# A change to a kernel

A Trainium2 kernel in Tile for eight cores. Each change is traced through the code before it is run; then its result is given, and at the end why.

## The inputs

From the reference program:

~~~python
D_MODEL = 1024
BATCH = 1
SEQ = 2048
DEPTH = 1
CHUNK = 64
EPS = 1e-6
HG_WIDTH = D_MODEL // 2
HG_DK = 128
HG_DV = 128
HG_HEADS = HG_WIDTH // HG_DK
RW_WIDTH = D_MODEL - HG_WIDTH
RW_HEAD = 64
RW_HEADS = RW_WIDTH // RW_HEAD
RW_DECAY_LORA = 64
RW_A_LORA = 64
RW_GATE_LORA = 128
RW_GN_EPS = 64e-5
HG_COLS = 4 * HG_WIDTH
RW_COLS = 3 * RW_WIDTH + RW_DECAY_LORA + RW_A_LORA + RW_GATE_LORA
IN_COLS = HG_COLS + RW_COLS
D_FF = ((8 * D_MODEL // 3 + 255) // 256) * 256
kernel_name = 'hymba_hgrn2_rwkv7_hybrid_block'
_drawn_inputs = setup_float32
def setup_float32(seed: int = 0) -> dict:
    key = jax.random.key(0)
    ks = jax.random.split(key, 24)
    f32 = jnp.float32
    nrm = lambda k, shape, s: jax.random.normal(k, shape, f32) * s
    return {
        'x': jax.random.normal(ks[0], (BATCH, SEQ, D_MODEL), f32),
        'norm1_w': 1.0 + nrm(ks[1], (DEPTH, D_MODEL), 0.05),
        'w_in': nrm(ks[2], (DEPTH, D_MODEL, IN_COLS), D_MODEL ** -0.5),
        'hg_lower_bounds': nrm(ks[3], (DEPTH + 1, HG_WIDTH), 0.1),
        'hg_norm_w': 1.0 + nrm(ks[4], (DEPTH, HG_WIDTH), 0.05),
        'rw_mix': jax.random.uniform(ks[5], (DEPTH, RW_COLS), f32),
        'rw_w0': jax.random.uniform(ks[6], (DEPTH, RW_WIDTH), f32, -5.0, -0.5),
        'rw_w2': nrm(ks[7], (DEPTH, RW_DECAY_LORA, RW_WIDTH), 0.1 * RW_DECAY_LORA ** -0.5),
        'rw_a0': nrm(ks[8], (DEPTH, RW_WIDTH), 0.5),
        'rw_a2': nrm(ks[9], (DEPTH, RW_A_LORA, RW_WIDTH), 0.5 * RW_A_LORA ** -0.5),
        'rw_g2': nrm(ks[10], (DEPTH, RW_GATE_LORA, RW_WIDTH), RW_GATE_LORA ** -0.5),
        'rw_k_k': 0.85 + nrm(ks[11], (DEPTH, RW_WIDTH), 0.05),
        'rw_k_a': 1.0 + nrm(ks[12], (DEPTH, RW_WIDTH), 0.05),
        'rw_r_k': nrm(ks[13], (DEPTH, RW_HEADS, RW_HEAD), 0.1),
        'rw_ln_w': 1.0 + nrm(ks[14], (DEPTH, RW_WIDTH), 0.05),
        'rw_ln_b': nrm(ks[15], (DEPTH, RW_WIDTH), 0.02),
        'w_out': nrm(ks[16], (DEPTH, D_MODEL, D_MODEL), D_MODEL ** -0.5),
        'norm2_w': 1.0 + nrm(ks[17], (DEPTH, D_MODEL), 0.05),
        'ffn_w1': nrm(ks[18], (DEPTH, D_MODEL, D_FF), D_MODEL ** -0.5),
        'ffn_w3': nrm(ks[19], (DEPTH, D_MODEL, D_FF), D_MODEL ** -0.5),
        'ffn_w2': nrm(ks[20], (DEPTH, D_FF, D_MODEL), D_FF ** -0.5),
        'final_norm_w': 1.0 + nrm(ks[21], (D_MODEL,), 0.05),
    }
def setup_float32(seed=0):
    import zlib
    import numpy as np
    out = dict(_drawn_inputs(seed))
    spreads = {}
    factors = {'hg_lower_bounds': 8.0,
     'hg_norm_w': 2.844,
     'rw_w2': 8.0,
     'rw_k_k': 3.921,
     'rw_k_a': 2.761,
     'rw_ln_w': 3.086,
     'rw_ln_b': 7.759,
     'norm2_w': 2.686}
    for name, (base, spread) in spreads.items():
        noise = np.random.default_rng([zlib.crc32(name.encode()), seed]).standard_normal(out[name].shape)
        drawn = base * np.exp(spread * noise) if base else spread * noise
        out[name] = __import__('jax').numpy.asarray(drawn.astype(out[name].dtype))
    for name, factor in factors.items():
        out[name] = (out[name] * factor).astype(out[name].dtype)
    return out
def setup_inputs():
    return {k: jnp.asarray(v).astype(jnp.bfloat16) for k, v in setup_float32(0).items()}
~~~

## The kernel

This version passes the check below. Parts that the changes do not touch are left out, as marked.

~~~python
import itertools
import math
import ml_dtypes
import numpy as np
import concourse.bass as bass
from concourse import mybir
from concourse.libnrt import PhysicalAddress, get_dma_mask_from_physical, logical_to_physical_core_id
AF = mybir.ActivationFunctionType
OP = mybir.AluOpType
BF = mybir.dt.bfloat16
F32 = mybir.dt.float32
P = 128
GROUPS = [list(range(8))]
C0 = math.exp(-0.5)
EPS = 1e-6
GN_EPS = 64e-5
def input_shard_spec():
    return {}
def _consts():
    i = np.arange(P)
    eye = np.eye(P)
    blk = (i[:, None] // 64 == i[None, :] // 64).astype(np.float64)
    cols = [eye, blk, eye - blk / 64, blk / 64, np.full((P, P), 1 / 128.0)]
    s, t = (i % 64)[:, None], np.arange(64)[None, :]
    cols += [-(t > s).astype(np.float64), (t >= s).astype(np.float64)]
    cols.append((s == t).astype(np.float64))
    for b in (1, 2, 4, 8, 16, 32):
        cols.append((((t // b) % 2 == 1) & (s // b == t // b - 1)).astype(np.float64))
    return np.concatenate(cols, axis=1).astype(ml_dtypes.bfloat16)
def _select():
    sel = np.zeros((8, 16, 2))
    for c in range(8):
        if c > 0:
            sel[c, c - 1, 0] = 1
        sel[c, 7 + c, 1] = 1
    return sel.astype(ml_dtypes.bfloat16)
def kernel(tc, ins, outs):
    nc = tc.nc
    V, A, G, T = nc.vector, nc.scalar, nc.gpsimd, nc.tensor
# ... lines 40 to 43 left out
    NCON = _consts().shape[1]
    const = tc.alloc_tile_pool(name="const", bufs=1)
    wst = tc.alloc_tile_pool(name="wst", bufs=4)
    main = tc.alloc_tile_pool(name="main", bufs=1)
    segp = tc.alloc_tile_pool(name="segp", bufs=2)
    tmp = tc.alloc_tile_pool(name="tmp", bufs=2)
    psa = tc.alloc_tile_pool(name="psa", bufs=3, space=bass.MemoryType.PSUM)
    psb = tc.alloc_tile_pool(name="psb", bufs=2, space=bass.MemoryType.PSUM)
    def behind(a, b):
        tc.add_manual_dep(a.ins, b.ins.name, mybir.DependencyInfo(mybir.DependencyClass.NoSync, mybir.DependencyReason.DATA), reason="order")
    phase = dict(pre=None, insts=[], ln=False)
    def act(out_, in_, func, **kw):
        i = A.activation(out_, in_, func, **kw)
        if func not in (AF.Square, AF.Identity):
            if phase["pre"] is not None:
                behind(i, phase["pre"])
            phase["insts"].append(i)
        return i
    def table(name):
        p = A.preload_act_table_set(name)
        if phase["pre"] is not None:
            behind(p, phase["pre"])
        for i in phase["insts"]:
            behind(p, i)
        phase.update(pre=p, insts=[], ln="log" in name)
    def pa(s, shape, dt=F32, name="pa"):
        return psa.tile(shape, dt, tag=f"a{s}", name=name)
    def pb(shape, dt=F32, name="pb"):
        return psb.tile(shape, dt, tag="b", name=name)
    x = ins["x"][0]
    xs = [main.tile([P, 1024], BF, name=f"x{s}") for s in range(2)]
    xh = tmp.tile([16, 1024], BF, tag="k2", bufs=3, name="xh")
    con = const.tile([P, NCON], BF, name="con")
    sel = const.tile([16, 2], BF, name="sel")
# ... lines 78 to 89 left out
    def param_rows(tile, names, eng, off=0):
        for nm, r in names:
            ap = ins[nm]
            if nm == "rw_r_k":
                src = ap[0].rearrange("(j q) k -> j (q k)", q=2)
            elif nm == "hg_lower_bounds":
                src = ap.rearrange("l (r p) -> (l r) p", p=P)
            else:
                src = ap[0].rearrange("(r p) -> r p", p=P)
            eng.dma_start(out=tile[off:off + r, :], in_=src)
            off += r
    prow1 = const.tile([30, P], BF, name="prow1")
    prow2 = const.tile([40, P], BF, name="prow2")
# ... lines 103 to 105 left out
    def load_win(c0, n, parts=1):
        t = wst.tile([P, 8, 512], BF, tag="w", name="wchunk")
        m = n // parts
        for i in range(parts):
            nc.sync.dma_start(out=t[:, :, i * m:(i + 1) * m], in_=w_in[:, :, c0 + i * m:c0 + (i + 1) * m])
        return t
    HGC = 2048
    w_lin = load_win(HGC + 1536, 256)
    nc.scalar.dma_start(out=con[:, P:NCON], in_=cdram[:, P:NCON])
    w_k = load_win(HGC + 512, 512, 2)
    param_rows(prow2, [("rw_ln_w", 4), ("rw_ln_b", 4), ("hg_norm_w", 4), ("hg_lower_bounds", 8)], nc.sync, 20)
    w2p = const.tile([P, 512], BF, name="w2p")
    a2p = const.tile([P, 512], BF, name="a2p")
    g2s = const.tile([P, 512], BF, name="g2s")
# ... lines 120 to 122 left out
    nhalf = const.tile([P, 1], F32, name="nhalf")
    G.memset(nhalf[:], -0.5)
    c_eps = const.tile([P, 1], F32, name="c_eps")
    G.memset(c_eps[:], EPS)
    c_gn = const.tile([P, 1], F32, name="c_gn")
    G.memset(c_gn[:], GN_EPS)
    c_ln = const.tile([P, 1], F32, name="c_ln")
    G.memset(c_ln[:], 10.0 * math.log(2.0))
    c_lh = const.tile([P, 1], F32, name="c_lh")
    G.memset(c_lh[:], math.log(0.5))
    prm = const.tile([P, 70], F32, name="prm")
    pp = pa(0, [P, 30], BF)
    T.transpose(pp[:], prow1[:], ident[0:30, 0:30])
    V.tensor_copy(prm[:, 0:30], pp[:])
    nw1, mix, a0h, w0h = prm[:, 0:8], prm[:, 8:22], prm[:, 26:30], prm[:, 22:26]
    nw2, kkw, kaw, rkw = prm[:, 30:38], prm[:, 38:42], prm[:, 42:46], prm[:, 46:50]
    lnw, lnb, hgn = prm[:, 50:54], prm[:, 54:58], prm[:, 58:62]
    omix = const.tile([P, 14], F32, name="omix")
    V.tensor_scalar(omix[:], mix, -1.0, 1.0, OP.mult, OP.add)
    V.tensor_scalar(prm[:, 22:30], prm[:, 22:30], 0.5, None, OP.mult)
    def rstd_of(src, n, name, pool=None):
        junk = (pool or tmp).tile([P, 1024], BF, tag="k2", bufs=1 if pool else 3, name="junk")
        ss = (pool or tmp).tile([P, 1], F32, tag="ss", bufs=2, name="ss")
        act(junk[0:n, :], src, AF.Square, accum_out=ss[0:n, :])
        ms = (pool or tmp).tile([P, 1], F32, tag="ms", bufs=2, name="ms")
        V.tensor_scalar(ms[0:n, :], ss[0:n, :], 1.0 / 1024, EPS, OP.mult, OP.add)
        rs = (pool or tmp).tile([P, 1], F32, tag="rs", bufs=2, name=name)
        if phase["ln"]:
            act(rs[0:n, :], ms[0:n, :], AF.Ln)
            act(rs[0:n, :], rs[0:n, :], AF.Exp, scale=-0.5)
        else:
            G.tensor_tensor(rs[0:n, :], ms[0:n, :], nhalf[0:n, :], OP.pow)
        return rs
    bc3 = lambda ap, n: ap.unsqueeze(2).to_broadcast([P, ap.shape[1], n])
    hT = main.tile([P, 8, 258], BF, name="hT")
    for s in range(2):
        rs = rstd_of(xs[s][:], P, "rs")
        xn = tmp.tile([P, 1024], BF, tag="k2", bufs=3, name="xn")
        V.tensor_scalar(xn[:], xs[s][:], rs[:], None, OP.mult)
        pt = pb([P, 8, 128], BF)
        for k in range(8):
            T.transpose(pt[:, k, :], xn[:, k * P:(k + 1) * P], ident)
        V.tensor_tensor(hT[:, :, 129 * s + 1:129 * s + 129], pt[:], bc3(nw1, 128), OP.mult)
    rs = rstd_of(xh[:], 16, "rsh")
    xhn = tmp.tile([16, 1024], BF, tag="k2", bufs=3, name="xhn")
    V.tensor_scalar(xhn[:], xh[:], rs[0:16, :], None, OP.mult)
    ph = pb([P, 8, 2])
    for k in range(8):
        T.matmul(ph[:, k, :], lhsT=xhn[:, k * P:(k + 1) * P], rhs=sel[:], start=True, stop=True)
    V.tensor_tensor(hT[:, :, 0:258:129], ph[:], bc3(nw1, 2), OP.mult)
    G.memset(w2p[64:128, :], 0.0)
    G.memset(a2p[0:64, :], 0.0)
    rs64 = const.tile([P, 1024], BF, name="rs64")
    G.memset(rs64[:], 1.0)
    G.memset(rs64[:].rearrange("p (a t) -> p a t", t=64)[:, :, 0:1], 0.0)
    last_mm, turn = [None], [0]
    def proj(w, c0, one_tag=False):
        turn[0] += 1
        ps = pb([P, 258]) if one_tag or turn[0] % 2 else pa(1, [P, 258])
        for k in range(8):
            last_mm[0] = T.matmul(ps[:], lhsT=w[:, k, c0:c0 + P], rhs=hT[:, k, :], start=k == 0, stop=k == 7)
        v = ps[:].rearrange("p (s t) -> p s t", s=2)
        return v[:, :, 1:129], v[:, :, 0:128]
    def shifted(w, c0, ct, dst):
        cur, prev = proj(w, c0)
        t1 = tmp.tile([P, 2, 128], F32, tag="f1", bufs=3, name="t1")
        act(t1[:], cur, AF.Identity, scale=omix[:, ct:ct + 1])
        V.scalar_tensor_tensor(dst, prev, mix[:, ct:ct + 1], t1[:], OP.mult, OP.add)
    big = lambda name, dt=BF: main.tile([P, 2, 4, 128], dt, name=name)
    b1 = lambda name, shape=(P, 2, 512), dt=BF: tmp.tile(list(shape), dt, tag="b2" if dt == BF else "f2", bufs=5 if dt == BF else 3, name=name)
    flat = lambda t: t.rearrange("p s j t -> p (s j t)")
    cn = lambda t: t.rearrange("p s j (n t) -> p (s j n) t", n=2)
    sgf, kf, qf, gn = big("sgf", F32), big("kf"), big("qf"), big("gn")
    vhg = main.tile([P, 2, 512], BF, name="vhg")
    sgm, aT, gT = big("sgm", F32), big("aT"), big("gT")
    kT, rT, vT = big("kT"), big("rT"), big("vT")
    lin = main.tile([P, 2, 128], BF, name="lin")
    l12 = tmp.tile([P, 2, 128], F32, tag="f1", bufs=3, name="l12")
    shifted(w_lin, 0, 12, l12[:])
    act(lin[0:64], l12[0:64], AF.Tanh)
    V.tensor_copy(lin[64:128], l12[64:128])
    dg = main.tile([P, 2, 128], BF, name="dg")
    l13 = tmp.tile([P, 2, 128], F32, tag="f1", bufs=3, name="l13")
    shifted(w_lin, 128, 13, l13[:])
    td = tmp.tile([P, 2, 128], F32, tag="f1", bufs=3, name="td")
    act(td[:], l13[:], AF.Tanh, scale=0.5)
    G.tensor_scalar(dg[:], td[:], 0.5, 0.5, OP.mult, OP.add)
    for j in range(4):
        ps = pb([P, 2, 2, 128])
        T.matmul(ps[:, 0], lhsT=w2p[:, j * P:(j + 1) * P], rhs=lin[:], start=True, stop=True)
        T.matmul(ps[:, 1], lhsT=a2p[:, j * P:(j + 1) * P], rhs=lin[:], start=True, stop=True)
        for k, (dst, b) in enumerate(((sgm, w0h), (aT, a0h))):
            ts = tmp.tile([P, 2, 128], F32, tag="f1", bufs=3, name="ts")
            act(ts[:], ps[:, k], AF.Tanh, scale=0.5, bias=b[:, j:j + 1])
            G.tensor_scalar(dst[:, :, j, :], ts[:], 0.5, 0.5, OP.mult, OP.add)
    def late_params():
        pp = pa(0, [P, 40], BF)
        with tc.issue_after(last_mm[0].ins):
            T.transpose(pp[:], prow2[:], ident[0:40, 0:40])
        V.tensor_copy(prm[:, 30:70], pp[:])
        V.tensor_scalar(oka[:], kaw, -1.0, 1.0, OP.mult, OP.add)
        V.tensor_sub(lb[:], prm[:, 62:66], prm[:, 66:70])
        act(lb[:], lb[:], AF.Tanh, scale=0.5)
        V.tensor_scalar(holb[:], lb[:], -0.25, 0.25, OP.mult, OP.add)
        V.tensor_scalar(hlb[:], lb[:], 0.25, 0.75, OP.mult, OP.add)
        V.tensor_scalar(hgnh[:], hgn, 0.5, None, OP.mult)
    oka, lb, holb, hlb, hgnh = (const.tile([P, 4], F32, name=n) for n in ("oka", "lb", "holb", "hlb", "hgnh"))
    def hg_proj():
        w = load_win(512, 512)
        yield
        for h in range(4):
            cur, _ = proj(w, h * P, True)
            t = tmp.tile([P, 2, 128], F32, tag="f1", bufs=3, name="sg")
            act(t[:], cur, AF.Tanh, scale=0.5)
            V.tensor_scalar(sgf[:, :, h, :], t[:], holb[:, h:h + 1], hlb[:, h:h + 1], OP.mult, OP.add)
            G.tensor_scalar(kf[:, :, h, :], sgf[:, :, h, :], -1.0, 1.0, OP.mult, OP.add)
            yield
        w = load_win(0, 512)
        for h in range(4):
            cur, _ = proj(w, h * P, True)
            t = tmp.tile([P, 2, 128], BF, tag="s1", bufs=8, name="sil")
            act(t[:], cur, AF.Tanh, scale=0.5)
            V.scalar_tensor_tensor(qf[:, :, h, :], t[:], 1.0, cur, OP.add, OP.mult)
            yield
        w = load_win(1024, 512)
        for s in range(2):
            ps = pb([P, 512])
            for k in range(8):
                T.matmul(ps[:], lhsT=hT[:, k, 129 * s + 1:129 * s + 129], rhs=w[:, k, :], start=k == 0, stop=k == 7)
            A.copy(vhg[:, s, :], ps[:])
            yield
        w = load_win(1536, 512)
        for h in range(4):
            cur, _ = proj(w, h * P, True)
            t = tmp.tile([P, 2, 128], BF, tag="s1", bufs=8, name="sil")
            act(t[:], cur, AF.Tanh, scale=0.5)
            V.scalar_tensor_tensor(gn[:, :, h, :], t[:], 1.0, cur, OP.add, OP.mult)
            G.tensor_scalar(gn[:, :, h, :], gn[:, :, h, :], hgnh[:, h:h + 1], None, OP.mult)
            yield
        for j in range(4):
            ps = pb([P, 2, 128])
            T.matmul(ps[:], lhsT=g2s[:, j * P:(j + 1) * P], rhs=dg[:], start=True, stop=True)
            A.copy(gT[:, :, j, :], ps[:])
            if j % 2:
                yield
    st = lambda name, shape, dt=BF, n=1: segp.tile(list(shape), dt, tag=name, name=name, bufs=n)
    bdsc = main.tile([P, 2, 4, 128], BF, name="bdsc")
    G.memset(bdsc[:], 0.0)
    hsnd = main.tile([P, 8, 2, 66], BF, name="hsnd")
    G.memset(hsnd[:, :, :, 65:66], 0.0)
    late = {}
    rs64f = rs64[:]
    heads = [(j, q) for j in range(4) for q in range(2)]
    H = lambda n: slice(64 * n, 64 * n + 64)
    hg = {}
    rw = [dict(), dict()]
    def hg_local():
        table("natural_log_exp_and_others")
        lf = b1("lf", (P, 2, 4, 128), F32)
        act(flat(lf[:]), flat(sgf[:]), AF.Ln)
        hb = b1("hb", (P, 2, 4, 128), F32)
        V.tensor_tensor_scan(flat(hb[:]), rs64f, flat(lf[:]), 0.0, OP.mult, OP.add)
        yield
        hbc = cn(hb[:])
# ... lines 287 to 289 left out
        fl3 = lambda t: t[:].rearrange("p s t -> p (s t)")
        act(fl3(ex), flat(hc[:]), AF.Exp, bias=c_lh[:])
        act(fl3(ex2), flat(hc[:]), AF.Exp, scale=-1.0)
        eref, elr, dec = (main.tile([P, 16], F32, name=n) for n in ("eref", "elr", "dec"))
        act(eref[:], hbc[:, :, 32], AF.Exp)
# ... lines 295 to 297 left out
        qe = main.tile([P, 2, 4, 128], BF, name="qe", tag="kT")
# ... lines 299 to 309 left out
        for s in range(2):
            ps = pb([P, 4, 64])
            for n in range(2):
                for h in range(4):
                    T.matmul(ps[H(n), h, :], lhsT=ke[:, s, h, H(n)], rhs=qe[:, s, h, H(n)], start=True, stop=True)
            for n in range(2):
                V.tensor_tensor(bdsc[H(n), s, :, H(n)], ps[H(n)], hgm[H(n)].unsqueeze(1).to_broadcast([64, 4, 64]), OP.mult)
            pst = pb([P, 4, 128], BF)
            for h in range(4):
                T.transpose(pst[:, h, :], keu[:, s, h, :], ident)
            ket = tmp.tile([P, 4, 128], BF, tag="s1", bufs=8, name="ket")
            A.copy(ket[:], pst[:])
            yield
            u0 = main.tile([P, 4, 128], BF, name=f"u0_{s}")
            for n in range(2):
                ps = pb([P, 4, 128])
                for h in range(4):
                    T.matmul(ps[:, h], lhsT=ket[H(n), h, :], rhs=vhg[H(n), s, h * P:(h + 1) * P], start=True, stop=True)
                if n == 0:
                    A.copy(u0[:], ps[:])
                else:
                    for h in range(4):
                        V.scalar_tensor_tensor(hsnd[:, 2 * h:2 * h + 2, s, 0:64], u0[:, h, :].rearrange("p (v c) -> p v c", v=2),
                                               dec[:, s * 8 + h * 2 + 1:s * 8 + h * 2 + 2], ps[:, h].rearrange("p (v c) -> p v c", v=2), OP.mult, OP.add)
                yield
            u0s.append(u0)
        eh = main.tile([P, 16], BF, name="eh")
        e2v = lambda t: t[:].rearrange("p (m n) -> p m n", n=2)
# ... lines 338 to 341 left out
        yield
        hg.update(eh=eh, qe=qe, u0=u0s)
    def a2a(dst, src):
        with tc.collective(replica_groups=GROUPS, shared_outs=[dst], sems=1) as cc:
            (sem,) = cc.sems
            inc = cc.remote_dma_broadcast_einops(dst, src, remote_sem=sem, rearrange="R P S F -> S P R F")
            cc.wait_inc(sem, inc, acquire=[dst])
    def hg_exchange():
        hrcv = late["hrcv"] = main.tile([P, 8, 2, 66], BF, name="hrcv", tag="aT")
        a2a(hrcv[:].rearrange("p c s f -> p c (s f)"), hsnd[:].rearrange("p c s f -> p c (s f)"))
    def hg_chain():
        HST = late["HST"] = main.tile([P, 8, 2, 64], BF, name="HST", tag="kf")
        hrcv = late["hrcv"]
        V.memset(HST[:, 0, 0, :], 0.0)
        for k in range(15):
            c, s, c1, s1 = k % 8, k // 8, (k + 1) % 8, (k + 1) // 8
            V.scalar_tensor_tensor(HST[:, c1, s1, :], HST[:, c, s, :], hrcv[:, c, s, 64:65], hrcv[:, c, s, 0:64], OP.mult, OP.add)
            if k % 2 == 0:
                yield
    def hg_return():
        HST, hin = late["HST"], main.tile([P, 8, 2, 64], BF, name="hin", tag="qf")
        late["hin"] = hin
        a2a(hin[:].rearrange("p c s f -> p c (s f)"), HST[:].rearrange("p c s f -> p c (s f)"))
    kraw, kp = big("kraw"), big("kp")
    ew = {}
    def rw_decay():
        cw = b1("cw", (P, 2, 4, 128), F32)
        V.tensor_tensor_scan(flat(cw[:]), rs64f, flat(sgm[:]), 0.0, OP.mult, OP.add)
        cwc = b1("cwc", (P, 2, 4, 128), F32)
        cwv = cn(cw[:])
# ... lines 372 to 375 left out
        e1, e2, e3 = (main.tile([P, 2, 4, 128], BF, name=n) for n in ("e1", "e2", "e3"))
        emid, wc = (main.tile([P, 16], BF, name=n) for n in ("emid", "wc"))
        act(flat(e1[:]), flat(cwc[:]), AF.Exp, scale=-C0)
        act(flat(e3[:]), flat(cwc[:]), AF.Exp, scale=C0)
        act(flat(e2[:]), flat(cwx[:]), AF.Exp, scale=-C0)
        act(emid[:], cwv[:, :, 31], AF.Exp, scale=-C0)
        act(wc[:], cwv[:, :, 63], AF.Exp, scale=-C0)
        dgw = main.tile([P, 2, 4, 128], BF, name="dgw")
        G.tensor_tensor(cn(dgw[:]), id64.unsqueeze(1).to_broadcast([P, 16, 64]), wc[:].unsqueeze(2).to_broadcast([P, 16, 64]), OP.mult)
        ew.update(e1=e1, e2=e2, e3=e3, emid=emid, dgw=dgw)
        yield
    def rw_keys():
        for j in range(4):
            V.tensor_scalar(kraw[:, :, j, :], kT[:, :, j, :], kkw[:, j:j + 1], None, OP.mult)
        sq = b1("sq", (P, 2, 4, 128))
        act(flat(sq[:]), flat(kraw[:]), AF.Square)
        nrm = b1("nrm", (P, 2, 512), F32)
        for s in range(2):
            ps = pa(s, [P, 512])
            T.matmul(ps[:], lhsT=jones, rhs=sq[:, s].rearrange("p j t -> p (j t)"), start=True, stop=True)
            V.tensor_scalar(nrm[:, s, :], ps[:], 1e-24, None, OP.max)
        yield
        fl3 = lambda t: t[:].rearrange("p s t -> p (s t)")
        table("natural_log_exp_and_others")
        act(fl3(nrm), fl3(nrm), AF.Ln, scale=float(2 ** 20))
        inv = b1("inv")
        act(fl3(inv), fl3(nrm), AF.Exp, scale=-0.5, bias=c_ln[:])
        table("exp_and_others")
        for j in range(4):
            V.tensor_scalar(kp[:, :, j, :], aT[:, :, j, :], kaw[:, j:j + 1], oka[:, j:j + 1], OP.mult, OP.add)
        V.tensor_tensor(flat(kp[:]), flat(kp[:]), flat(kT[:]), OP.mult)
        yield
        b16 = main.tile([P, 4, 2, 2, 512], BF, name="b16", tag="rcv")
# ... lines 409 to 425 left out
    def rw_recep():
# ... lines 427 to 433 left out
        brk = ew["brk"] = main.tile([P, 2, 4, 128], BF, name="brk", tag="kraw")
# ... lines 435 to 437 left out
        yield
    def tokmajor(s, src, dst, scale=None):
        ps = pa(s, [P, 4, 128], BF)
        for j in range(4):
            T.transpose(ps[:, j, :], src[:, j * P:(j + 1) * P], ident)
        pv = ps[:].rearrange("p j (q k) -> p (j q) k", q=2)
        if scale is None:
            A.copy(dst, pv)
        else:
            A.mul(dst, pv, scale)
    def rw_local(s):
        d = rw[s]
        arr, btk = ew["arr"][:, s], ew["btk"][:, s]
        AB, AK = st(f"AB{s}", (P, 8, 2, 64)), st(f"AK{s}", (P, 8, 2, 64))
        mbc = mask_ar.unsqueeze(1).to_broadcast([P, 4, 2, 64])
        def score(k, dst):
            for q in range(2):
                ps = pa(s, [P, 4, 2, 64])
                for j in range(4):
                    for n in range(2):
                        c = slice(j * P + 64 * n, j * P + 64 * n + 64)
                        T.matmul(ps[H(n), j], lhsT=btk[H(q), k, c], rhs=arr[H(q), :, c], start=True, stop=True)
                V.tensor_tensor(dst[:, q::2], ps[:], mbc, OP.mult)
# ... lines 461 to 465 left out
        for b in (1, 2, 4, 8, 16, 32):
            mb[b] = tmp.tile([P, 8, 64], BF, tag=f"mb{s}" if b > 1 else f"Y{s}", bufs=5 if b > 1 else 2, name="mb")
        V.tensor_tensor(mb[1][:], mt, bcl(levs[1]), OP.mult)
        Tt = tmp.tile([P, 8, 64], BF, tag=f"Tt{s}", bufs=2, name="Tt")
# ... lines 470 to 474 left out
        ps = pa(s, [P, 8, 64])
# ... lines 476 to 478 left out
        Tm = tmp.tile([P, 8, 64], BF, tag=f"Tm{s}", bufs=2, name="Tm")
# ... lines 480 to 482 left out
        for b in (2, 4, 8, 16, 32):
# ... lines 484 to 487 left out
            Y = tmp.tile([P, 8, 64], BF, tag=f"Y{s}", bufs=2, name="Y")
# ... lines 489 to 498 left out
            Ttn = tmp.tile([P, 8, 64], BF, tag=f"Tt{s}", bufs=2, name="Tt")
            A.copy(Ttn[:], ps[:])
            if b < 32:
# ... lines 502 to 505 left out
                Tmn = tmp.tile([P, 8, 64], BF, tag=f"Tm{s}", bufs=2, name="Tm")
                V.tensor_tensor(Tmn[:], ps[:], Tm[:], OP.add)
                Tm = Tmn
            Tt = Ttn
            yield
            if b == 2:
                vt, rtk = st(f"vt{s}", (P, 8, 64)), st(f"rtk{s}", (P, 8, 64))
                bht, kht = st(f"bht{s}", (P, 8, 64)), st(f"kht{s}", (P, 8, 64))
                x0 = segp.tile([P, 8, 128], BF, name="x0", tag=f"snd{s}", bufs=1)
                tokmajor(s, vT[:, s].rearrange("p j t -> p (j t)"), vt[:])
                tokmajor(s, ew["aru"][:, s, 0], x0[:, :, 0:64], -1.0)
            if b == 4:
                tokmajor(s, ew["btu"][:, s, 0], bht[:])
                ps = pa(s, [P, 8, 64])
                for h in range(8):
                    for n in range(2):
# ... lines 522 to 528 left out
        for hh in (0, 4):
            ps = pa(s, [P, 4, 128])
            for h in range(4):
                for n in range(2):
                    T.matmul(ps[H(n), h], lhsT=Tt[H(n), hh + h, :], rhs=x0[H(n), hh + h, :], start=True, stop=True)
            (A.copy if hh == 0 else V.tensor_copy)(pq[:, hh:hh + 4, :], ps[:])
        yield
        snd = segp.tile([P, 8, 192], BF, name="snd", tag=f"snd{s}", bufs=1)
        V.memset(snd[0:64, :, 128:192], 0.0)
        ps = pa(s, [P, 8, 64])
        dv = ew["dgw"][:, s].rearrange("p j (n t) -> p j n t", n=2)
        for q in range(2):
# ... lines 541 to 546 left out
        A.copy(snd[:, :, 0:64], ps[:])
        ps = pa(s, [P, 8, 64])
        for h in range(8):
            for n in range(2):
                T.matmul(ps[H(1 - n), h], lhsT=bht[H(n), h, :], rhs=pq[H(n), h, 64:128], start=True, stop=False)
                T.matmul(ps[H(1 - n), h], lhsT=kht[H(n), h, :], rhs=vt[H(n), h, :], start=False, stop=True)
        V.tensor_copy(snd[:, :, 64:128], ps[:])
        ps = pa(s, [P, 8, 64])
        for q in range(2):
            T.matmul(ps[64:128, q::2, :], lhsT=ident[:, H(q)], rhs=dv[:, :, 0, :], start=True, stop=False)
# ... lines 557 to 561 left out
        yield
        ps = pa(s, [P, 8, 64])
        for h in range(8):
            for n in range(2):
                T.matmul(ps[H(n), h], lhsT=pq[H(n), h, 0:64], rhs=AB[H(n), h, 1, :], start=True, stop=False)
                T.matmul(ps[H(n), h], lhsT=rtk[H(n), h, :], rhs=ident[H(n), H(n)], start=False, stop=True)
        rh = segp.tile([P, 8, 64], BF, name="rh", tag=f"bht{s}", bufs=1)
        A.copy(rh[:], ps[:])
        ps = pa(s, [P, 512])
        T.matmul(ps[:], lhsT=jones, rhs=ew["brk"][:, s].rearrange("p j t -> p (j t)"), start=True, stop=True)
        bv = st(f"bv{s}", (P, 4, 128))
        V.tensor_tensor(bv[:], ps[:].rearrange("p (a t) -> p a t", a=4), vT[:, s], OP.mult)
        d.update(rh=rh, bv=bv, pq=pq, AB=AB, AK=AK, vt=vt)
        yield
    ST = [main.tile([P, 9, 64], BF, name=f"ST{s}") for s in range(2)]
    def rw_exchange(s):
        rcv = st(f"rcv{s}", (P, 8, 192))
        a2a(rcv[:], rw[s]["snd"][:])
        rw[s]["rcv"] = rcv
    def rw_chain(s):
        rcv = rw[s]["rcv"]
        lo, hi = slice(0, 64), slice(64, 128)
        if s == 0:
            V.memset(ST[0][lo, 0, :], 0.0)
        pm, pn = pa(s, [P, 8, 64]), pa(s, [P, 8, 64])
        for c in range(8):
            T.matmul(pn[lo, c], lhsT=rcv[hi, c, 0:64], rhs=rcv[hi, c, 64:128], start=True, stop=True)
        for c in range(8):
            T.matmul(pm[lo, c], lhsT=rcv[hi, c, 128:192], rhs=rcv[hi, c, 0:64], start=True, stop=True)
        B2 = tmp.tile([P, 8, 64], BF, tag="s1", bufs=8, name="B2")
        V.tensor_tensor(B2[lo], pn[lo], rcv[lo, :, 64:128], OP.add)
        M2 = tmp.tile([P, 8, 64], BF, tag="s1", bufs=8, name="M2")
        A.copy(M2[lo], pm[lo])
        yield "pairs"
        if s == 1:
            V.tensor_copy(ST[1][lo, 0, :], ST[0][lo, 8, :])
        ps = pb([P, 8, 64])
        for c in range(8 if s == 0 else 7):
            T.matmul(ps[lo, c], lhsT=M2[lo, c, :], rhs=ST[s][lo, c, :], start=True, stop=True)
            V.tensor_tensor(ST[s][lo, c + 1, :], ps[lo, c], B2[lo, c, :], OP.add)
            yield
        px = pa(s, [P, 8, 64])
        for c in range(8):
            T.matmul(px[hi, c], lhsT=rcv[lo, c, 0:64], rhs=ST[s][lo, c, :], start=True, stop=True)
        V.tensor_tensor(ST[s][hi, 0:8, :], px[hi], rcv[hi, :, 64:128], OP.add)
        yield
    def rw_return(s):
        hst = segp.tile([P, 8, 64], BF, name="hst", tag=f"rtk{s}", bufs=1)
        a2a(hst[:], ST[s][:, 0:8, :])
        rw[s]["hst"] = hst
    oTs = [main.tile([P, 8, 128], BF, name=f"oT{s}", tag=f"e{s + 2}") for s in range(2)]
    fl = lambda ap: ap.rearrange("p a t -> p (a t)")
    s1 = lambda name: tmp.tile([P, 4, 128], BF, tag="s1", bufs=8, name=name)
    def hg_finish(s):
        oT = oTs[s]
        eh = hg["eh"][:].rearrange("p (s h n) -> p s h n", s=2, h=4)[:, s]
        h4 = late["hin"][:, :, s, :].rearrange("p (h v) c -> p h v c", v=2)
        sts = [s1("s0"), s1("s1")]
        for n in range(2):
            (V, G)[s].tensor_tensor(sts[n][:].rearrange("p h (v c) -> p h v c", v=2), h4, eh[:, :, n:n + 1].unsqueeze(3).to_broadcast([P, 4, 2, 64]), OP.mult)
            yield
        a0_, a1_ = sts
        po = pa(s, [P, 4, 128])
        for h in range(4):
            T.matmul(po[:, h], lhsT=vhg[:, s, h * P:(h + 1) * P], rhs=bdsc[:, s, h, :], start=True, stop=False)
            T.matmul(po[:, h, 0:64], lhsT=a0_[:, h, :], rhs=hg["qe"][:, s, h, 0:64], start=False, stop=False)
            T.matmul(po[:, h, 64:128], lhsT=hg["u0"][s][:, h, :], rhs=hg["qe"][:, s, h, 64:128], start=False, stop=False)
            T.matmul(po[:, h, 64:128], lhsT=a1_[:, h, :], rhs=hg["qe"][:, s, h, 64:128], start=False, stop=True)
        sq = s1("osq")
        act(sq[:], po[:], AF.Square)
        os_ = s1("os")
        V.tensor_tensor(os_[:], po[:], gn[:, s], OP.mult)
        yield
        pm = pa(s, [P, 512])
        T.matmul(pm[:], lhsT=hones, rhs=fl(sq[:]), start=True, stop=True)
        l1 = b1("l1", (P, 512), F32)
        act(l1[:], pm[:], AF.Ln, bias=c_eps[:])
        yield
        r1 = s1("r1")
        act(fl(r1[:]), l1[:], AF.Exp, scale=-0.5)
        yield
        V.tensor_tensor(oT[:, 0:4, :], os_[:], r1[:], OP.mult)
        yield
    def rw_gates(s):
        bv = rw[s]["bv"]
        for j in range(4):
            act(bv[:, j, :], bv[:, j, :], AF.Identity, bias=lnb[:, j:j + 1])
        G.tensor_tensor(bv[:], bv[:], gT[:, s], OP.mult)
        for j in range(4):
            A.mul(gT[:, s, j, :], gT[:, s, j, :], lnw[:, j:j + 1])
        yield
    def rw_finish(s):
        d, oT = rw[s], oTs[s]
        y = s1("y")
        for n in range(2):
            py = pa(s, [P, 4, 64])
            for h, (j, q) in enumerate(heads):
                T.matmul(py[H(q), j], lhsT=d["pq"][H(n), h, 64:128], rhs=d["AB"][H(n), h, 1, :], start=True, stop=False)
                T.matmul(py[H(q), j], lhsT=d["vt"][H(n), h, :], rhs=d["AK"][H(n), h, 1, :], start=False, stop=False)
                T.matmul(py[H(q), j], lhsT=d["hst"][H(n), h, :], rhs=d["rh"][H(n), h, :], start=False, stop=True)
            (A.copy if n == 0 else V.tensor_copy)(y[:, :, H(n)], py[:])
        yield
        pc = pa(s, [P, 512])
        T.matmul(pc[:], lhsT=cent, rhs=fl(y[:]), start=True, stop=True)
        sq2 = s1("osq2")
        act(fl(sq2[:]), pc[:], AF.Square)
        yield
        pv = pa(s, [P, 512])
        T.matmul(pv[:], lhsT=j64, rhs=fl(sq2[:]), start=True, stop=True)
        yc = s1("yc")
        V.tensor_tensor(fl(yc[:]), pc[:], gT[:, s].rearrange("p a t -> p (a t)"), OP.mult)
        l2 = b1("l2", (P, 512), F32)
        act(l2[:], pv[:], AF.Ln, bias=c_gn[:])
        yield
        r2 = s1("r2")
        act(fl(r2[:]), l2[:], AF.Exp, scale=-0.5)
        yield
        V.tensor_tensor(yc[:], yc[:], r2[:], OP.mult)
        V.tensor_tensor(oT[:, 4:8, :], yc[:], d["bv"][:], OP.add)
        yield
    def out_proj(s):
        d, oT = rw[s], oTs[s]
        x1 = main.tile([P, 1024], F32, name=f"x1_{s}", tag=("sgm", "sgf")[s])
        d["x1"] = x1
        pso = [pb([P, 512]) if s == 0 else pa(0, [P, 512]) for n in range(2)]
        for kk in (0, 4):
            for n in range(2):
                if kk == 0:
                    T.matmul(pso[n][:], lhsT=ident, rhs=xs[s][:, n * 512:(n + 1) * 512], start=True, stop=False)
                for k in range(kk, kk + 4):
                    T.matmul(pso[n][:], lhsT=oT[:, k, :], rhs=wout[n][:, k, :], start=False, stop=k == 7)
            yield
        ss2 = [tmp.tile([P, 1], F32, tag=f"ssq{n}", bufs=2, name="ssq") for n in range(2)]
        junk = tmp.tile([P, 1024], BF, tag="k2", bufs=3, name="junk")
        for n in range(2):
            act(junk[:, n * 512:(n + 1) * 512], pso[n][:], AF.Square, accum_out=ss2[n][:])
        ms = tmp.tile([P, 1], F32, tag="ms", bufs=2, name="ms")
        V.tensor_tensor(ms[:], ss2[0][:], ss2[1][:], OP.add)
        yield
        rs = tmp.tile([P, 1], F32, tag="rs", bufs=2, name="rs2")
        act(rs[:], ms[:], AF.Ln, scale=1.0 / 1024, bias=c_eps[:])
        act(rs[:], rs[:], AF.Exp, scale=-0.5)
        yield
        xn = tmp.tile([P, 1024], BF, tag="k2", bufs=3, name="xn2")
        V.tensor_scalar(xn[:, 0:512], pso[0][:], rs[:], None, OP.mult)
        act(xn[:, 512:1024], pso[1][:], AF.Identity, scale=rs[:])
        yield
        for g in range(2):
            pt = pa(s, [P, 4, 128], BF)
            for k in range(4):
                T.transpose(pt[:, k, :], xn[:, (4 * g + k) * P:(4 * g + k + 1) * P], ident)
            V.tensor_tensor(h2[:, 4 * g:4 * g + 4, s * P:(s + 1) * P], pt[:], bc3(nw2[:, 4 * g:4 * g + 4], 128), OP.mult)
        for n in range(2):
            (A.copy if n == 0 else V.tensor_copy)(x1[:, n * 512:(n + 1) * 512], pso[n][:])
        yield
    w2v = ins["ffn_w2"][0].rearrange("(f p) n -> p f n", p=P)
    w1v = ins["ffn_w1"][0].rearrange("(k p) n -> p k n", p=P)
    w3v = ins["ffn_w3"][0].rearrange("(k p) n -> p k n", p=P)
    def gather_store(cc, s, ga, fo):
        phys = lambda lg, arm: logical_to_physical_core_id(lg, arm.node_id_4, trn_type="TRN2")
        sem = cc.sems[s]
        for arm in tc.SwitchCoreId([mybir.EngineType.Pool, mybir.EngineType.SP], n=128):
            r = arm.logical % 8
            root = phys(arm.logical - r, arm)
            to = PhysicalAddress.from_phys(root)
            masks = [get_dma_mask_from_physical(phys(arm.logical - r + k, arm), root) for k in range(8)]
            cc.remote_dma(ga[:, r, :], fo[:], remote_sem=sem, pid=to.pnc, routing_id=to.rid, dma_engine_mask=masks[r])
            if r == 0:
                cc.wait_inc(sem, sum(m.bit_count() for m in masks), acquire=[ga[:]])
                nc.sync.dma_start(out=out[0, s * 1024:(s + 1) * 1024, :].rearrange("(r p) f -> p r f", p=P), in_=ga[:])
    hid = main.tile([P, 22, 256], BF, name="hid", tag="rcv")
    up = {}
    def ffn_load(f0):
        m = min(4, 22 - f0) * P
        for nm, v in (("a", w1v), ("b", w3v)):
            t = up[f0, nm] = wst.tile([P, 8, 512], BF, tag="w", name="wup")
            nc.sync.dma_start(out=t[:, :, 0:m], in_=v[:, :, f0 * P:f0 * P + m])
    def ffn_first(s):
        ps = up["ps", s] = [pb([P, 4, 128]) if s == 0 else pa(nm, [P, 4, 128]) for nm in range(2)]
        for f in range(4):
            for pt, nm in zip(ps, "ab"):
                for k in range(8):
                    T.matmul(pt[:, f], lhsT=up[0, nm][:, k, f * P:(f + 1) * P], rhs=h2[:, k, s * P:(s + 1) * P], start=k == 0, stop=k == 7)
            yield
    def ffn_first_gate(s, pool):
        p1, p3 = up["ps", s]
        sl = pool.tile([P, 4, 128], BF, tag="sl", bufs=2, name="sl")
        act(sl[:], p1[:], AF.Silu)
        V.tensor_tensor(hid[:, 0:4, s * P:(s + 1) * P], p3[:], sl[:], OP.mult)
    def ffn():
        tmp.release()
        segp.release()
        ff = tc.alloc_tile_pool(name="ff", bufs=1)
        fw = main.tile([P, 1024], BF, name="fw", tag="kp")
        ga = [ff.tile([P, 8, 1024], BF, name=f"ga{s}") for s in range(2)]
        w2s = [ff.tile([P, 4 if i < 5 else 2, 1024], BF, name=f"w2c{i}") for i in range(6)]
        ffn_load(4)
        for _ in ffn_first(1):
            pass
        for s in range(2):
            ffn_first_gate(s, ff)
        for f0 in range(4, 22, 4):
            nf = min(4, 22 - f0)
            if f0 + 4 < 22:
                ffn_load(f0 + 4)
            for g in range(0, nf, 2):
                p1, p3 = pa(0, [P, 2, 256]), pa(1, [P, 2, 256])
                for pt, wt in ((p1, up[f0, "a"]), (p3, up[f0, "b"])):
                    for f in range(2):
                        for k in range(8):
                            T.matmul(pt[:, f], lhsT=wt[:, k, (g + f) * P:(g + f + 1) * P], rhs=h2[:, k, :], start=k == 0, stop=k == 7)
                sl = ff.tile([P, 2, 256], BF, tag="sl", bufs=2, name="sl")
                act(sl[:], p1[:], AF.Silu)
                V.tensor_tensor(hid[:, f0 + g:f0 + g + 2, :], p3[:], sl[:], OP.mult)
        for f0 in range(0, 22, 4):
            nf = min(4, 22 - f0)
            nc.sync.dma_start(out=w2s[f0 // 4][:, 0:nf, :], in_=w2v[:, f0:f0 + nf, :])
        nc.sync.dma_start(out=fw[:], in_=ins["final_norm_w"][:].unsqueeze(0).to_broadcast([P, 1024]))
        with tc.collective(replica_groups=GROUPS, shared_outs=[g[:] for g in ga], sems=2) as cc:
            for s in range(2):
                x1, fo = rw[s]["x1"], ff.tile([P, 1024], BF, name="fo", tag=("fo", "k2")[s], bufs=1)
                xw = wst.tile([P, 1024], F32, name="xw", tag="w")
                ms = None
                for c in ((slice(0, 512), slice(512, 1024)), (slice(0, 512), slice(512, 768), slice(768, 1024)))[s]:
                    m = c.stop - c.start
                    pd = pa(s, [P, m], name="pd")
                    for f in range(22):
                        T.matmul(pd[:], lhsT=hid[:, f, s * P:(s + 1) * P], rhs=w2s[f // 4][:, f % 4, c], start=f == 0, stop=f == 21)
                    V.tensor_tensor(x1[:, c], x1[:, c], pd[:], OP.add)
                    junk = ff.tile([P, 512], BF, tag="junk", bufs=2, name="junk")
                    ss = ff.tile([P, 1], F32, tag="ssq", bufs=3, name="ssq")
                    act(junk[:, 0:m], x1[:, c], AF.Square, accum_out=ss[:])
                    V.tensor_tensor(xw[:, c], x1[:, c], fw[:, c], OP.mult)
                    nm = ff.tile([P, 1], F32, tag="ms", bufs=3, name="ms")
                    V.tensor_scalar(nm[:], ss[:], 1.0 / 1024, EPS if ms is None else ms[:], OP.mult, OP.add)
                    ms = nm
                rs = ff.tile([P, 1], F32, tag="rs", bufs=2, name="rs3")
                G.tensor_tensor(rs[:], ms[:], nhalf[:], OP.pow)
                V.tensor_scalar(fo[:, 0:576], xw[:, 0:576], rs[:], None, OP.mult)
                act(fo[:, 576:1024], xw[:, 576:1024], AF.Identity, scale=rs[:])
                gather_store(cc, s, ga[s], fo)
        ff.release()
    h2 = main.tile([P, 8, 256], BF, name="h2", tag="hT")
    def drain(*gens):
        gens = list(gens)
        while gens:
            for g in list(gens):
                if next(g, "end") == "end":
                    gens.remove(g)
    def step(g, n=1):
        for _ in range(n):
            if next(g, "end") == "end":
                return False
        return True
    side, hgp = rw_decay(), hg_proj()
    w_r = load_win(HGC, 512)
    step(hgp)
    for w, dst, ct in ((w_k, kT, 4), (w_r, rT, 0), (None, vT, 8)):
        w = w or load_win(HGC + 1024, 512)
        for j in range(4):
            shifted(w, j * P, ct + j, dst[:, :, j, :])
            if ct == 4 and j == 0:
                late_params()
            step(side)
            if ct == 4 and j or ct != 4:
                step(hgp)
        if ct == 4:
            side = itertools.chain(rw_keys(), side)
        elif ct == 0:
            side = itertools.chain(rw_recep(), side)
    while step(side):
        pass
    g0, g1, hgl = rw_local(0), rw_local(1), itertools.chain(hgp, hg_local())
    for _ in range(2):
        step(g0)
        step(hgl)
    while step(g0):
        step(g1)
        step(hgl)
    while step(hgl):
        pass
    wov = ins["w_out"][0].rearrange("(k p) n -> p k n", p=P)
    wout = []
    for n in range(2):
        t = wst.tile([P, 8, 512], BF, tag="w", name="woutc")
        nc.sync.dma_start(out=t[:], in_=wov[:, :, n * 512:(n + 1) * 512])
        wout.append(t)
    ffn_load(0)
    rw_exchange(0)
    hg_exchange()
    with tc.manual_schedule(engines={mybir.EngineType.PE, mybir.EngineType.DVE, mybir.EngineType.Activation}):
        c0, hc = rw_chain(0), hg_chain()
        while step(g1):
            pass
        rw_exchange(1)
        while step(c0):
            step(hc)
        while step(hc):
            pass
        hg_return()
        rw_return(0)
        drain(rw_gates(0), rw_gates(1))
        f0, f1, h0, h1 = rw_finish(0), rw_finish(1), hg_finish(0), hg_finish(1)
        o0, o1, u0 = out_proj(0), out_proj(1), ffn_first(0)
        c1 = rw_chain(1)
        step(c1, 6)
        step(h1, 2)
        step(c1), step(h0), step(c1), step(h0)
        while step(c1):
            pass
        rw_return(1)
        for g in (f0, h0, h1, f0, h0, f0, h1, h0, f0, h1, h0, f0, h1):
            step(g)
        drain(f0, h0, h1)
        for g in (o0, o1, f1, f1, f1, o0, f1, f1, o0, o1, o0, o1, o0, o1, o0, u0, o1, u0, u0, o1, u0):
            step(g)
        drain(f1, o0, u0, o1)
        table("silu_and_others")
    ffn()
    for p in (psb, psa, main, wst, const):
        p.release()
~~~

## The check

Each version is built for the chip and then run in the instruction-level simulator with its race detector on. The run must end, and the outputs must be finite and agree with the reference within bounds. A version can fail by a data race, a semaphore race, a deadlock, NaN or inf, wrong values, a read of memory that it has not written, or a refusal by the build. The simulator fills memory that was never written with NaN and refuses most reads of bytes that still belong to an earlier tile. Tile gives a tile its slot at its first write; tiles of one tag take their slots in the order in which the code first writes them, while other ready work may be reordered; a deadlock over slots is found when the kernel is built. The race detector takes semaphore waits and drains, with what follows from them, as order. Queue order serves between TensorE's matmuls and transposes, except in the row-tile case below; on another engine it does not order a compute instruction's write after an earlier compute instruction's read, whatever the distance. It also counts as data races, when nothing orders them, two engines on one PSUM bank and 32-partition quadrant, reads included; two matmuls from different row tiles of one tiling mode into one bank and quadrant; and two Pool instructions in which different Q7 cores both read or both write the same 16 partitions, the cores being counted from each operand's start partition. A wait on an engine's compute instruction covers its earlier compute instructions. Most reads of SBUF or PSUM bytes last written under another tensor's name are refused, padding included.

## Change 1, to the kernel above

~~~diff
--- before.py
+++ after.py
@@ -251,20 +251,25 @@
                 T.matmul(ps[:], lhsT=hT[:, k, 129 * s + 1:129 * s + 129], rhs=w[:, k, :], start=k == 0, stop=k == 7)
             A.copy(vhg[:, s, :], ps[:])
             yield
-        w = load_win(1536, 512)
-        for h in range(4):
-            cur, _ = proj(w, h * P, True)
-            t = tmp.tile([P, 2, 128], BF, tag="s1", bufs=8, name="sil")
-            act(t[:], cur, AF.Tanh, scale=0.5)
-            V.scalar_tensor_tensor(gn[:, :, h, :], t[:], 1.0, cur, OP.add, OP.mult)
-            G.tensor_scalar(gn[:, :, h, :], gn[:, :, h, :], hgnh[:, h:h + 1], None, OP.mult)
-            yield
+    def gate_proj(w):
         for j in range(4):
-            ps = pb([P, 2, 128])
+            ps = pa(1, [P, 2, 128])
             T.matmul(ps[:], lhsT=g2s[:, j * P:(j + 1) * P], rhs=dg[:], start=True, stop=True)
             A.copy(gT[:, :, j, :], ps[:])
             if j % 2:
                 yield
+        for h in range(4):
+            ps = pa(1 if h < 2 else 0, [P, 258])
+            for k in range(8):
+                T.matmul(ps[:], lhsT=w[:, k, h * P:(h + 1) * P], rhs=hT[:, k, :], start=k == 0, stop=k == 7)
+                if k == 3:
+                    yield
+            cur = ps[:].rearrange("p (s t) -> p s t", s=2)[:, :, 1:129]
+            t = tmp.tile([P, 2, 128], BF, tag="s1", bufs=8, name="sil")
+            act(t[:], cur, AF.Tanh, scale=0.5)
+            yield
+            V.tensor_scalar(t[:], t[:], 1.0, hgnh[:, h:h + 1], OP.add, OP.mult)
+            V.tensor_tensor(gn[:, :, h, :], t[:], cur, OP.mult)
     st = lambda name, shape, dt=BF, n=1: segp.tile(list(shape), dt, tag=name, name=name, bufs=n)
     bdsc = main.tile([P, 2, 4, 128], BF, name="bdsc")
     G.memset(bdsc[:], 0.0)
@@ -645,11 +650,10 @@
     def rw_gates(s):
         bv = rw[s]["bv"]
         for j in range(4):
-            act(bv[:, j, :], bv[:, j, :], AF.Identity, bias=lnb[:, j:j + 1])
-        G.tensor_tensor(bv[:], bv[:], gT[:, s], OP.mult)
-        for j in range(4):
+            V.scalar_tensor_tensor(bv[:, j, :], bv[:, j, :], lnb[:, j:j + 1], gT[:, s, j, :], OP.add, OP.mult)
             A.mul(gT[:, s, j, :], gT[:, s, j, :], lnw[:, j:j + 1])
-        yield
+            if j % 2:
+                yield
     def rw_finish(s):
         d, oT = rw[s], oTs[s]
         y = s1("y")
@@ -690,7 +694,9 @@
                     T.matmul(pso[n][:], lhsT=ident, rhs=xs[s][:, n * 512:(n + 1) * 512], start=True, stop=False)
                 for k in range(kk, kk + 4):
                     T.matmul(pso[n][:], lhsT=oT[:, k, :], rhs=wout[n][:, k, :], start=False, stop=k == 7)
-            yield
+                if kk == 0:
+                    yield
+        yield
         ss2 = [tmp.tile([P, 1], F32, tag=f"ssq{n}", bufs=2, name="ssq") for n in range(2)]
         junk = tmp.tile([P, 1024], BF, tag="k2", bufs=3, name="junk")
         for n in range(2):
@@ -707,10 +713,11 @@
         act(xn[:, 512:1024], pso[1][:], AF.Identity, scale=rs[:])
         yield
         for g in range(2):
-            pt = pa(s, [P, 4, 128], BF)
+            pt = pa(g, [P, 4, 128], BF)
             for k in range(4):
                 T.transpose(pt[:, k, :], xn[:, (4 * g + k) * P:(4 * g + k + 1) * P], ident)
             V.tensor_tensor(h2[:, 4 * g:4 * g + 4, s * P:(s + 1) * P], pt[:], bc3(nw2[:, 4 * g:4 * g + 4], 128), OP.mult)
+        yield
         for n in range(2):
             (A.copy if n == 0 else V.tensor_copy)(x1[:, n * 512:(n + 1) * 512], pso[n][:])
         yield
@@ -737,7 +744,7 @@
             t = up[f0, nm] = wst.tile([P, 8, 512], BF, tag="w", name="wup")
             nc.sync.dma_start(out=t[:, :, 0:m], in_=v[:, :, f0 * P:f0 * P + m])
     def ffn_first(s):
-        ps = up["ps", s] = [pb([P, 4, 128]) if s == 0 else pa(nm, [P, 4, 128]) for nm in range(2)]
+        ps = up["ps", s] = [pa(1, [P, 4, 128]) if s == 0 else pb([P, 4, 128]) for nm in range(2)]
         for f in range(4):
             for pt, nm in zip(ps, "ab"):
                 for k in range(8):
@@ -840,6 +847,7 @@
         step(hgl)
     while step(hgl):
         pass
+    w_g = load_win(1536, 512)
     wov = ins["w_out"][0].rearrange("(k p) n -> p k n", p=P)
     wout = []
     for n in range(2):
@@ -854,28 +862,37 @@
         while step(g1):
             pass
         rw_exchange(1)
+        gp = gate_proj(w_g)
+        step(c0)
+        table("exp_and_others")
         while step(c0):
             step(hc)
+            step(gp)
         while step(hc):
             pass
         hg_return()
         rw_return(0)
-        drain(rw_gates(0), rw_gates(1))
+        gate = itertools.chain(rw_gates(0), rw_gates(1))
+        c1 = rw_chain(1)
+        while step(c1):
+            if not step(gp):
+                step(gate)
+        rw_return(1)
+        while step(gp):
+            pass
+        while step(gate):
+            pass
+        table("natural_log_exp_and_others")
         f0, f1, h0, h1 = rw_finish(0), rw_finish(1), hg_finish(0), hg_finish(1)
         o0, o1, u0 = out_proj(0), out_proj(1), ffn_first(0)
-        c1 = rw_chain(1)
-        step(c1, 6)
         step(h1, 2)
-        step(c1), step(h0), step(c1), step(h0)
-        while step(c1):
-            pass
-        rw_return(1)
+        step(h0, 2)
         for g in (f0, h0, h1, f0, h0, f0, h1, h0, f0, h1, h0, f0, h1):
             step(g)
         drain(f0, h0, h1)
-        for g in (o0, o1, f1, f1, f1, o0, f1, f1, o0, o1, o0, o1, o0, o1, o0, u0, o1, u0, u0, o1, u0):
+        for g in (o0, o0, f1, o1, f1, o1, f1, o0, f1, f1, o0, o1, o0, o0, o1, o0, o1, u0, o1, u0, o1, u0):
             step(g)
-        drain(f1, o0, u0, o1)
+        drain(f1, u0, o0, o1)
         table("silu_and_others")
     ffn()
     for p in (psb, psa, main, wst, const):
~~~

### Trace

1. The hunks, in order.
 - `hg_proj` loses its last column block and the `gT` loop.
 - New `gate_proj(w)`: PSUM `pa(1)`/`pa(0)` instead of `pb`, `t` in tag `s1`, and `gn` by two Vector instructions.
 - `rw_gates`: one Vector instruction per j replaces ScalarE Identity plus Pool multiply; two yields instead of one.
 - `out_proj`: a yield inside the `n` loop for `kk == 0`, one after the `kk` loop, `pt = pa(g, ...)`, and a yield before the `x1` copies.
 - `ffn_first`: s=0 uses `pa(1)` twice, s=1 uses `pb` twice.
 - Top level: `w_g` is a fifth `w` tile ahead of `wout`/`wup`; two more table loads; `rw_chain(1)` runs before the finishers; new step lists.

2. Shortened `hg_proj`. Its yields are now 1 + 4 + 4 + 2 = 11. The driver calls `step(hgp)` 1 + 3 + 4 + 4 = 12 times, so the twelfth returns False. Does `itertools.chain(hgp, hg_local())` cope with an exhausted generator? Yes, it moves on to `hg_local`. That starts five steps earlier against `g0`, after `while step(side)` has ended, so `kT` and the f2 users of `rw_decay`/`rw_keys` precede it in code. Printed PSUM use there is `pb`; that of `rw_local` is `pa(s)`. Parts of `hg_local` and `rw_local` are left out.

3. `w` slots. Four slots take `w_g`, `wout[0]`, `wout[1]` and `up[0,"a"]`; `up[0,"b"]` needs a fifth. Could this be a cycle? Older chunks were last read in `hg_proj` and `shifted`, before this point. `w_g` is last read by the h=3 matmuls of `gate_proj`, which need `hT`, `w_g` and the PE order behind `step(c0)` and the first `step(c1)`; those need `rw_exchange(0)`, `hg_exchange` and `rw_exchange(1)`, which do not use the `w` tile. The first reader of `up[0,"b"]` is `u0`, far later on PE. SP is not in the manual engine set, so the waiting load need not be placed ahead of the exchange. `ffn_load(4)` then takes the two `wout` slots after `out_proj`. No cycle.

4. Are `hT`, `dg` and `g2s` still held at the later read? `h2` shares tag `hT`, and its first write is the Vector multiply in `out_proj`, behind the whole of `gate_proj` ("while step(gp)" precedes). `g2s` is in `const`, and `dg` has its own name as tag. `gT` and `gn` were already needed up to the finishers.

5. PSUM during chain 0. `step(c0)` takes two a0 banks, freed by `B2` and `M2`. The loop then yields nine times: c=0..7, then `px`. `gp` makes nine steps: two for `gT`, then h0a, h0b, h1a, h1b, h2a, h2b, h3a. The a1 tiles hold one bank at a time apart from two consecutive `gT` banks. On the ninth trip `px` takes an a0 bank, h2's last reader (`V.tensor_tensor(gn...)`) is emitted, then h3 takes a bank: at most three of three. Chain 0 holds one `b` bank. Each 258-column fp32 tile is 1032 bytes, inside a 2 KiB bank, and its split accumulation has the bank to itself, so no foreign `start=True` clears its bits.

6. Chain 1. Trip 1: `pm`, `pn` on a1, then gp's h3b finishes matmuls 4..7 and the tanh. Trip 2: c=0 on `pb`; `gp` does its two Vector instructions and ends, so `step(gate)` starts in the same trip. Trips 3 to 9 offer seven more gate steps; the chain of two `rw_gates` has four yields and an end. All is finished before `rw_return(1)`, and the two `while` loops mop up. The s1 tag: `B2`, `M2` and a `t` or two, of eight slots.

7. Values of `gn`: before ((t+1)·cur)·hgnh, now ((t+1)·hgnh)·cur, with one extra bf16 rounding of `t` and one less of `gn`. Operands: an immediate plus an fp32 `[P,1]` scalar, then one PSUM input, which VectorE permits. In `rw_gates`, (bv + lnb)·gT is the old formula, and both SBUF inputs start at partition 0, so the Trainium skill's cross-quadrant Vector hang does not arise. Does `A.mul` overwrite `gT[:, s, j]` before the Vector read? It is a write after a read of one tile on two engines, for which the dependency tracker emits a wait.

8. Activation tables. `hg_local` needs Ln and Exp; its last `act` lies before the region. `table("exp_and_others")` comes after `step(c0)`, and then only Tanh is called. The Trainium skill lists tanh with `exp_and_others`. `table("natural_log_exp_and_others")` follows the last Tanh and precedes every Ln/Exp of the finishers. Identity, Square and copies are not pinned; the Trainium skill calls cheap functions filler in every set. Activation is manually ordered, so the loads stay between them.

9. Yields of `out_proj`: n0, n1, kk=4, squares, rs, xn, transposes, copies: eight. In the list, o0 and o1 each make seven steps. o1's third step reads `oT[1][:, 4:8]`; all five f1 steps precede it, the fifth writing `V.tensor_tensor(oT[:, 4:8, :]...)`. o0's third reads `oT[0]`, complete after `drain(f0, h0, h1)`. u0's first step follows o0's seventh, which writes `h2[:, :, 0:128]` for all k.

10. Banks in that list. o0 holds both `b` banks to its last step. o1 holds two a0 banks; o0's `pt` for g=0 takes the third and frees it, and later o1's own `pt` does likewise. On a1, f1's `py`, `pc`, `pv` are released before o0's g=1 `pt`; u0 then holds two, and o1's g=1 `pt` takes the third and frees it. Nothing asks for `b` until `ffn_first(1)`, after the `drain` has emitted o0's `x1` copies. In `ffn`, `ffn_first_gate(0)` frees the a1 pair and s=1 frees the `b` pair; the f0=4 loop has the third a1 bank meanwhile. No slot cycle follows.

11. Row tiles: the matmuls of `gate_proj` contract over all 128 partitions, and each tile has its own bank; between users of a bank stands a ScalarE or VectorE read. The half-array matmuls of `rw_chain` are unchanged in shape. Pool loses the `gn` and `bv` instructions; the finisher's Pool multiplies start at partition 0.

12. Collectives keep their order: exchange 0, hg exchange, exchange 1, hg return, return 0, return 1. PE now waits for `rcv1` before any finisher, yet `rw_exchange(1)` depends on `g1`, emitted earlier on every core. `rw_return(1)` still precedes f1's reading of `hst`. No cross-core cycle.

13. Weighing: no place led to a failure. The riskiest new access is the late read of `w_g` with five `w` tiles on four slots; it is closed by `gate_proj` ending before `u0`, the first reader of `up[0,"b"]`. Next is a1 with u0's two banks plus `pt`, closed by the third slot. The residual doubt lies in the omitted lines of `hg_local` against `rw_local`. The forecast is that the version passes.

Verdict before the run: it passes the check (chance of passing: 86 in 100).

### Result

The version passed the check.

## Why change 1 passed

A near version deadlocked:

~~~text
concourse.bass_interp.DeadlockException: Deadlock detected!
Tile pb_2361 (needed by I-2370, InstMatmult from kernel.py::751) is waiting for a slot of tag 'b' of pool 'psb' (bufs=2); all of that tag's slots are held by pb_2218, pb_2360.
Tile wup_2537 (needed by I-2538, InstDMACopy from kernel.py::745) is waiting for a slot of tag 'w' of pool 'wst' (bufs=4); all of that tag's slots are held by wup_1742, wup_1744, wup_2461, wup_2463.
If the tiles on a line above must be live at the same time, raise bufs= for their tag or give some of them another tag.
[cut]
~~~

From that version to this one:

~~~diff
--- before.py
+++ after.py
@@ -714,5 +714,5 @@
         yield
         for g in range(2):
-            pt = pa(s, [P, 4, 128], BF)
+            pt = pa(g, [P, 4, 128], BF)
             for k in range(4):
                 T.transpose(pt[:, k, :], xn[:, (4 * g + k) * P:(4 * g + k + 1) * P], ident)
@@ -745,5 +745,5 @@
             nc.sync.dma_start(out=t[:, :, 0:m], in_=v[:, :, f0 * P:f0 * P + m])
     def ffn_first(s):
-        ps = up["ps", s] = [pb([P, 4, 128]) if s == 0 else pa(nm, [P, 4, 128]) for nm in range(2)]
+        ps = up["ps", s] = [pa(1, [P, 4, 128]) if s == 0 else pb([P, 4, 128]) for nm in range(2)]
         for f in range(4):
             for pt, nm in zip(ps, "ab"):
~~~

The place closest to breaking was tag `b` when `u0` starts. `out_proj(0)` holds both `b` slots as `pso`, and its `x1` copies are now its eighth step. The list gives `o0` seven steps, so the copies come only in `drain(f1, u0, o0, o1)`, after `u0`'s first matmuls. What keeps this right is `pa(1, [P, 4, 128]) if s == 0`: `u0` takes two of three a1 slots, free because all five `f1` steps precede it, and the third serves `o1`'s transposes of `g` = 1; those of `g` = 0 go to a0.

The near version put `u0` on `pb`. Its message says pb_2361, needed by a matmul, waits while pb_2218 and pb_2360 hold the tag. Likely pb_2360 is `u0`'s first tile, in the slot freed by `A.copy` of `pso[0]`, and pb_2218 is `pso[1]`. Its `V.tensor_copy` stands on Vector behind `o1`'s `h2` multiply, which needs transposes that stand on PE behind the waiting matmul: a cycle over the engines that `manual_schedule` holds in code order. The wup_2537 line is likely a consequence.

The kernel before the change also used `pb` there, but its `out_proj` had six steps, copies in the sixth, and all six `o0` steps preceded `u0`.

The deciding rule, that a tile waits for a slot of its tag, comes from the message.

On a chip. No chip run of this version is shown, and a pass in the simulator leaves that open.

The trace in hindsight. Step 10 decided it: "Nothing asks for `b` until `ffn_first(1)`, after the `drain` has emitted o0's `x1` copies". Its bank count and step 9's eight yields and seven list steps recount correctly. It did not spell out the Vector and PE cycle that the near version met.

Step 12 is false in "PE now waits for `rcv1` before any finisher": that is not new, since the old list also exhausted `c1` before the finishers' matmuls. Step 13 ranked `w_g` first; the near run points to the PSUM slots, which it put second.

Steps 2 and 8 rested partly on left-out lines of `hg_local`, and step 2 also on those of `rw_local`; the pass settles those doubts for the simulator.

To carry over. When a generator gains yields under a hand-ordered schedule, recount which step releases each PSUM slot against the first write of the next tile of that tag, and follow the releasing instruction through its engine's manual order.
